# A change to a kernel

A Trainium2 kernel in raw Bass. Each change is traced through the code before it is run; then its result is given, and at the end why.

## The inputs

From the reference program:

~~~python
D_MODEL = 1024
BATCH = 1
SEQ = 512
DEPTH = 1
DEC_BATCH = 8
DEC_SEQ = 1
PAST_LEN = 2048
PAGE_SIZE = 128
HEAD_DIM = 64
N_HEADS = D_MODEL // HEAD_DIM
N_KV = 4
HPG = N_HEADS // N_KV
CMP_STRIDE = 16
CMP_BLOCK = 2 * CMP_STRIDE
CMP_HIDDEN = HEAD_DIM
SEL_BLOCK = 64
N_SELECT = 16
WINDOW = 512
Q_BLOCK = 128
S5_WIDTH = D_MODEL // 2
S5_CH = 16
S5_GROUPS = S5_WIDTH // S5_CH
S5_STATE = 64
D_FF = 4 * D_MODEL
D_Q = N_HEADS * HEAD_DIM
D_KV = N_KV * HEAD_DIM
D_IN = D_Q + 6 * D_KV + 3 * N_HEADS + S5_WIDTH + 2 * D_MODEL
SPLITS = [D_Q, D_Q + 6 * D_KV, D_Q + 6 * D_KV + 3 * N_HEADS, D_Q + 6 * D_KV + 3 * N_HEADS + S5_WIDTH]
EPS = 1e-6
NEG = -1e30
FORCE = 1e4
WIN_CACHE = min(WINDOW, PAST_LEN)
N_PAGES = PAST_LEN // PAGE_SIZE
N_PHYS = DEC_BATCH * N_PAGES + max(1, (DEC_BATCH * N_PAGES) // 4)
kernel_name = 'nsa_s5_gated_hybrid_step'
~~~

The reference program's inputs, by name, type and shape:

~~~text
x_prompt: float32 [1, 512, 1024]
x_sample: float32 [8, 1, 1024]
cache_kv_cmp: float32 [160, 128, 2, 4, 64]
cache_kv_slc: float32 [160, 128, 2, 4, 64]
state_kv_win: float32 [8, 512, 2, 4, 64]
state_s5: float32 [8, 32, 64, 2]
page_table: int32 [8, 16]
norm_mix_pre: float32 [1024]
norm_mix_post: float32 [1024]
norm_mlp_pre: float32 [1024]
norm_mlp_post: float32 [1024]
w_in: float32 [1024, 5168]
cmp_pe_k: float32 [32, 64]
cmp_w1_k: float32 [32, 64, 64]
cmp_w2_k: float32 [64, 64]
cmp_pe_v: float32 [32, 64]
cmp_w1_v: float32 [32, 64, 64]
cmp_w2_v: float32 [64, 64]
s5_a_re: float32 [32, 64]
s5_a_im: float32 [32, 64]
s5_log_dt: float32 [32]
s5_b_re: float32 [32, 64, 16]
s5_b_im: float32 [32, 64, 16]
s5_c_re: float32 [32, 16, 64]
s5_c_im: float32 [32, 16, 64]
s5_d: float32 [512]
s5_w_glu: float32 [512, 512]
s5_b_glu: float32 [512]
w_branch_nsa: float32 [1024, 1024]
w_branch_s5: float32 [512, 1024]
w_out: float32 [1024, 1024]
w_mlp_up: float32 [1024, 4096]
w_mlp_down: float32 [4096, 1024]
~~~

## The kernel

This version passes the check below. Parts that the changes do not touch are left out, as marked.

~~~python
from contextlib import ExitStack
import numpy as np
import concourse.bass as bass
from concourse import mybir
ALU = mybir.AluOpType
ACT = mybir.ActivationFunctionType
AX = mybir.AxisListType.X
F32 = mybir.dt.float32
BF16 = mybir.dt.bfloat16
I32 = mybir.dt.int32
P = 128
D = 1024
KD = D // P
T = 512
TT = T // P
NB = 8
NT = T + NB
HALF = NT // 2
# ... lines 19 to 21 left out
NG, HPG, DH = 4, 4, 64
# ... lines 23 to 28 left out
SELB = 64
# ... lines 30 to 32 left out
G5, N5, C5 = 32, 64, 16
NST = G5 // 2
# ... lines 35 to 51 left out
NS = 3
# ... lines 53 to 125 left out
LANDED = [landed_counts(0), landed_counts(1)]
# ... lines 127 to 162 left out
def build(nc, a):
    with ExitStack() as ctx:
        def sb(name, shape, dt=F32):
            return ctx.enter_context(nc.sbuf_tensor(name, shape, dt))
        def sem(name):
            return ctx.enter_context(nc.semaphore(name))
# ... lines 169 to 172 left out
        hT = sb("hT", [P, KD, NT])
        QO = sb("QO", [P, 2 * KD * NT])
        KVU = sb("KVU", [P, 12 * NT])
# ... lines 176 to 178 left out
        small = sb("small", [P, 1696])
        qT = QO[:, 0:KD * NT].rearrange("p (k t) -> p k t", t=NT)
        oT = QO[:, KD * NT:].rearrange("p (k t) -> p k t", t=NT)
        kT = KVU[:, 0:4 * NT].rearrange("p (k t) -> p k t", t=NT)
        vtm = KVU[:, 4 * NT:4 * NT + 2048].rearrange("p (t c) -> p t c", t=TT)
        uT = KVU[:, 8 * NT:12 * NT].rearrange("p (k t) -> p k t", t=NT)
        ident = consts[:, CO_ID:CO_ID + P]
        used = [0]
        def tiny(n):
            used[0] += n
            assert used[0] <= 1696
            return small[:, used[0] - n:used[0]]
# ... lines 191 to 198 stand in the diff
        bco, apw, upw = pairs5[0:TAU], [(abr, abi)] + pairs5[TAU:2 * TAU - 1], pairs5[2 * TAU - 1:2 * TAU + 7]
        ssq, rstd = tiny(5), tiny(5)
        epsb, zcol = tiny(1), tiny(1)
        sqm = tiny(10).rearrange("p (t m) -> p t m", t=5)
        ssqa, rstda, preload = tiny(5), tiny(5), tiny(1)
        bglu, dvec = tiny(4), tiny(NST)
        h0T, buS, hSs = (tiny(2 * NST * NB).rearrange("p (r b i) -> p r b i", r=2, i=NST) for _ in range(3))
        hSp = tiny(2 * NST).rearrange("p (r i) -> p r i", r=2)
        gtm = tiny(TT * 3 * NH).rearrange("p (t c) -> p t c", t=TT)
        gs8 = tiny(3 * NH)
        gsTs = tiny(NB)
        pos = tiny(1)
        gd = tiny(3)
        dmx, dsm, dinv = tiny(3), tiny(3), tiny(3)
        amx, asm, ainv = tiny(8), tiny(8), tiny(8)
        cmx, csm = tiny(NH), tiny(NH)
        dsb = tiny(1)
        PS = ctx.enter_context(nc.psum_tensor("PS", [P, 8, 512], F32))
        consts_in = sem("consts_in")
        masks_in = sem("masks_in")
        x_in = [sem(f"x_in_{t}") for t in range(TT + 1)]
        gains_in = sem("gains_in")
        gains_full = sem("gains_full")
        gains_ready = sem("gains_ready")
        pages_in = sem("pages_in")
        rows_ready = sem("rows_ready")
        perm_ready = sem("perm_ready")
# ... lines 226 to 232 stand in the diff
        slab_in = [sem(f"slab_in{i}") for i in range(NS)]
        rows_in = [sem(f"rows_in{i}") for i in range(NS)]
        slab_used = sem("slab_used")
        act_ch = sem("act_ch")
# ... lines 237 to 240 left out
        yg_ready = sem("yg_ready")
        root_ready = sem("root_ready")
        xn_ready = sem("xn_ready")
        xnt_full = sem("xnt_full")
# ... lines 245 to 251 stand in the diff
        bb_ready = sem("bb_ready")
        c_in = sem("c_in")
        h0_in = sem("h0_in")
        power_ready = sem("power_ready")
        chunks_ready = sem("chunks_ready")
# ... lines 257 to 367 left out
        ldt2 = QO[0:NST, 3504:3506]
# ... lines 369 to 398 left out
        SA = QO[:, 4160:6209]
# ... lines 400 to 419 left out
        PTA = R[:, 1536:4096].rearrange("p (g c) -> p g c", c=P)
# ... lines 421 to 426 left out
        PP = R[:, 9824:11872].rearrange("p (s r c) -> p s r c", s=2, r=2)
        PTP = R[:, 11872:13920].rearrange("p (s k c) -> p s k c", s=2, k=2)
        VZ = R[:, 0:1024].rearrange("p (g h d) -> p g h d", g=NG, h=HPG)
        PTPC = [R[:, c:c + 512].rearrange("p (g c) -> p g c", g=NG) for c in (14784, 15296, 15808, 1024)]
# ... lines 431 to 433 left out
        RES = [KVU[:, 2 * NT * j:2 * NT * j + 2 * NT].rearrange("p (s t) -> p s t", s=2) for j in range(4)]
# ... lines 435 to 444 left out
        F = R[:, 0:2 * KD * NT].rearrange("p (s k t) -> p s k t", s=2, k=KD)
# ... lines 446 to 474 left out
        def unit_blocks(w):
            kind, c, x = SU[w]
            lo, hi = slice(0, HALF), slice(HALF, NT)
            if w < W_OUT:
                dst = RES[("ga", "gb", "na", "s5").index(kind)]
                return dst[:, 0, lo], dst[:, 0, hi], dst[:, 1, lo], dst[:, 1, hi]
            dst = zo if kind == "out" else F[:, c % 2] if kind == "up" else yacc
# ... lines 482 to 491 left out
        XN_AT = {t: 5 + k + 1 for k, t in enumerate(XN_TILES)}
# ... lines 493 to 534 left out
        def unit_weights(w):
            kind, c, x = SU[w]
            if w < W_OUT:
                n = SLAB[("gate" if kind in ("ga", "gb") else "branch", (x,))]
                at, nk = {"ga": (0, 8), "gb": (2048, 8), "na": (0, 8), "s5": (2048, 4)}[kind]
                S, c0 = slab(n)[:, at:at + 256 * nk].rearrange("p (k c) -> p k c", k=nk), 0
            else:
                n, nk = SLAB[(kind, (x // 2,) if kind == "out" else (c, x // 2))], KD
                S, c0 = slab(n).rearrange("p (k c) -> p k c", k=KD), 2 * P * (x % 2)
# ... lines 544 to 548 left out
        def slab(n):
            return stream[:, n % NS, :]
# ... lines 551 to 558 left out
        def wait_key_buffer(eng, k):
            if k == 0:
                eng.wait_ge(tables_done, 1)
            elif k == 1:
                eng.wait_ge(gp_ready, 1)
                eng.wait_ge(pair_full, U_H0 + 1)
# ... lines 565 to 567 left out
            elif k < 7:
                eng.wait_ge(pair_full, U_Y[3] + 1)
            else:
                eng.wait_ge(kt_ready, k - 2)
        def wait_slab(eng, n):
            if PLAN[n][2]:
                eng.wait_ge(slab_in[n % NS], LANDED[0][n])
            if PLAN[n][3]:
                eng.wait_ge(rows_in[n % NS], LANDED[1][n])
        def pair(u):
            return PS[:, 2 * (u % 2):2 * (u % 2) + 2, :]
        def halves(ap):
            return ap.rearrange("p (h t) -> p h t", h=2)
# ... lines 581 to 583 left out
        CW = [(0, NB, 0, kind) for kind in range(2)]
# ... lines 585 to 608 left out
        def scale_probs(eng, n, i, x, j, c0):
# ... lines 610 to 612 left out
            S = PP[:, n % 2, j, c0:c0 + P * (t + 1)]
# ... lines 614 to 623 left out
        def _(sp):
            sp.dma_start(consts[:, 0:P], a["consts"][:, 0:P]).then_inc(consts_in, 16)
            for t in range(TT):
                sp.dma_start(xtm[:, t, :], a["x_prompt"][0, P * t:P * t + P, :]).then_inc(x_in[t], 16)
            sp.dma_start(xtm[0:NB, TT, :], a["x_sample"].rearrange("b o d -> (b o) d")).then_inc(x_in[TT], 16)
            sp.dma_start(consts[:, P:CO_N], a["consts"][:, P:CO_N]).then_inc(masks_in, 16)
            def small_loads():
                sp.dma_start(dvec[96:128, :], a["s5_d"].rearrange("(i c) -> c i", c=32),
                             allow_slow_non_contiguous=True).then_inc(vec_in, 16)
                sp.dma_start(bglu[:, :], a["s5_b_glu"].rearrange("(k p) -> p k", p=P),
                             allow_slow_non_contiguous=True).then_inc(vec_in, 16)
                sp.dma_start(pages[:, :], a["page_table"].rearrange("b (o n) -> o (b n)", o=1).to_broadcast(
                    [P, NB * N_PAGES])).then_inc(pages_in, 16)
            def state_load():
                sp.wait_ge(xn_ready, TT + 1)
                sp.dma_start(st0, a["state_s5"].rearrange("b (i g) n r -> (b i) (g n r)", g=2)).then_inc(h0_in, 16)
            wq = a["w_in"].rearrange("(k p) c -> p k c", p=P)
            slc = a["cache_kv_slc"].rearrange("n t k g d -> n t (k g d)")
            def compression_weights():
                sp.wait_ge(kt_ready, 4)
                for k, kv in enumerate("kv"):
                    w1 = a[f"cmp_w1_{kv}"].rearrange("(f q s) (e i) h -> f q i (s e) h", f=2, q=4, e=2)
                    pe_ = a[f"cmp_pe_{kv}"].rearrange("(f q s) (e i) -> q i f (s e)", f=2, q=4, e=2)
                    for q in range(4):
                        for f in range(2):
                            col = 64 * (f ^ k)
                            sp.dma_start(w1c[32 * q:32 * q + 32, k, :, col:col + 64], w1[f, q]).then_inc(w1_in, 16)
                            sp.dma_start(peT[32 * q:32 * q + 32, k, f], pe_[q, :, f],
                                         allow_slow_non_contiguous=True).then_inc(w1_in, 16)
                    for half in range(2):
                        sp.dma_start(w2[64 * k:64 * k + 64, 64 * half:64 * half + 64],
                                     a[f"cmp_w2_{kv}"]).then_inc(w1_in, 16)
            def key_loads(*units):
                sp.wait_ge(pages_in, 16)
                for k in units:
                    wait_key_buffer(sp, k)
                    for x in range(0, 8, 2):
                        at = 8 * k + x
                        v = sp.value_load(pages[0:1, at:at + 1], min_val=0, max_val=N_PHYS - 1)
                        sp.dma_start(key_pages(k)[:, x, :], slc[bass.DynSlice(v, 1)].rearrange("o t c -> (o t) c")
                                     [:, 0:256]).then_inc(keys_sp[key_buffer(k)], 16)
            for n, (kind, arg, count, _) in enumerate(PLAN):
                if count == 0:
                    continue
                if n >= NS:
# ... lines 669 to 680 stand in the diff
                        key_loads(2, 3)
                    if arg[0] == C_KV + 2 * KVW:
                        key_loads(4, 5, 6)
                        compression_weights()
                        key_loads(7, 8, 9)
                    if arg[0] == C_GN:
                        key_loads(10, 11, 12, 13)
                elif kind == "q":
                    dst = S.rearrange("p (k h j d) -> p k h j d", k=KD, h=HPG, j=2)
                    for j in range(2):
                        for h in range(HPG):
                            c0 = ((2 * arg[0] + j) * HPG + h) * DH
                            sp.dma_start(dst[:, :, h, j, :], wq[:, :, c0:c0 + DH]).then_inc(done, 16)
                    if n == 1:
                        state_load()
                elif kind == "cmp":
                    for s_ in kv_store:
                        sp.wait_ge(s_, 16)
                    for q in range(4):
                        sp.dma_start(S[32 * q:32 * q + 32, 0:2048], a["kv_cmp_prompt"].rearrange(
                            "o (n q s) k g d -> q (o n) (s k g d)", q=4, s=4)[q]).then_inc(done, 16)
                    key_loads(14, 15)
                elif kind == "winrows":
                    kv, bh = arg
                    dst = S.rearrange("p (b g c) -> p b g c", b=4, g=4)
                    for b4 in range(4):
                        src = a["state_kv_win"][4 * bh + b4 if kv else 2 * b4 + bh].rearrange("(g t) k x d -> t k g (x d)", t=P)[:, kv]
                        sp.dma_start(dst[:, b4], src).then_inc(done, 16)
                elif kind == "vpage":
                    dst = S.rearrange("p (x c) -> p x c", x=16)
# ... lines 711 to 715 left out
                elif kind == "glu":
                    sp.dma_start(S[:, 0:2048].rearrange("p (k c) -> p k c", k=4),
                                 a["s5_w_glu"].rearrange("(k p) c -> p k c", p=P)).then_inc(done, 16)
                elif kind == "gate":
                    dst = S.rearrange("p (w k c) -> p w k c", w=2, c=2 * P)
                    for w in range(2):
                        c0 = C_GM + w * D + 2 * P * arg[0]
                        sp.dma_start(dst[:, w], wq[:, :, c0:c0 + 2 * P]).then_inc(done, 16)
                elif kind == "branch":
                    c0 = 2 * P * arg[0]
                    dst = S[:, 0:2048].rearrange("p (k c) -> p k c", c=2 * P)
                    wn = a["w_branch_nsa"].rearrange("(q j h d) c -> q j d h c", q=2, j=2, h=HPG)
                    for q in range(2):
                        for j in range(2):
                            sp.dma_start(dst[64 * j:64 * j + 64, 4 * q:4 * q + 4, :],
                                         wn[q, j][:, :, c0:c0 + 2 * P]).then_inc(done, 16)
                    sp.dma_start(S[:, 2048:3072].rearrange("p (k c) -> p k c", c=2 * P),
                                 a["w_branch_s5"].rearrange("(k p) c -> p k c", p=P)[:, :, c0:c0 + 2 * P]
                                 ).then_inc(done, 16)
                elif kind == "out":
                    sp.dma_start(S.rearrange("p (k c) -> p k c", c=512),
                                 a["w_out"].rearrange("(k p) c -> p k c", p=P)[:, :, 512 * arg[0]:512 * arg[0] + 512]
                                 ).then_inc(done, 16)
                elif kind == "up":
                    sp.dma_start(S.rearrange("p (k c) -> p k c", c=512),
                                 a["w_mlp_up"].rearrange("(k p) c -> p k c", p=P)
                                 [:, :, D * arg[0] + 512 * arg[1]:D * arg[0] + 512 * arg[1] + 512]).then_inc(done, 16)
                elif kind == "down":
                    sp.dma_start(S.rearrange("p (k c) -> p k c", c=512),
# ... lines 745 to 752 stand in the diff
            def link(ins):
                n_ch[0] += 1
                ins.then_inc(pool_ch, 1)
# ... lines 756 to 761 stand in the diff
                                   allow_slow_non_contiguous=True).then_inc(bld_in, 16)
            pool.wait_ge(unit_ready, 1)
            def square(to, of):
                (vr, vi), (xr, xi) = to, of
                nc.gpsimd.tensor_tensor(tp0, xi, xi, ALU.mult)
# ... lines 767 to 778 left out
            of = (cs, sn)
# ... lines 780 to 812 left out
            for n, (kind, arg, _, count) in enumerate(PLAN):
# ... lines 814 to 816 left out
                b, half = arg
                for c in range(2):
                    pool.indirect_dma_start(
                        slab(n)[:, 2048 * c:2048 * c + 2048], None, cmp_rows, bass.IndirectOffsetOnAxis(
                            ap=row_cmp[:, 4 * b + 2 * half + c:4 * b + 2 * half + c + 1], axis=0)).then_inc(rows_in[n % NS], 16)
# ... lines 822 to 856 left out
            for w in range(W_END, W_END + 4):
                q1, _, u2, u3 = unit_work(w)
# ... lines 859 to 868 left out
        def _(act):
            n_ch = [0]
            def link(ins):
                n_ch[0] += 1
                ins.then_inc(act_ch, 1)
                act.wait_ge(act_ch, n_ch[0])
            def root(c0, c1, rows):
                return nc.scalar.activation(ssq[0:rows, c0:c1], ssq[0:rows, c0:c1], ACT.Sqrt, scale=1.0 / D,
                                            bias=epsb[0:rows, :])
            def input_roots():
                for t, r in enumerate(ROWS):
                    act.wait_ge(x_in[t], 16)
# ... lines 881 to 897 stand in the diff
            nc.scalar.activation(sn, ang2, ACT.Sin)
            nc.scalar.activation(sh, ang2, ACT.Sin, scale=0.5).then_inc(trig_ready, 1)
            for r, name in enumerate(("s5_c_re", "s5_c_im")):
                for g in range(2):
                    act.dma_start(CN[:, r, :, 64 * g:64 * g + 64],
                                  a[name].rearrange("(f g) c n -> (g c) f n", f=4)).then_inc(c_in, 16)
            nc.scalar.activation(R[:, 4096:10240], zcol.to_broadcast([P, 6144]), ACT.Copy).then_inc(gp_zero, 1)
            def chunk_copies(ii):
# ... lines 906 to 908 left out
                for tau in range(TAU):
                    nc.scalar.activation(UC[32 * tau:32 * tau + 32, ii::4, NB:NB + NK],
                                         uT[rows, :, tau:T:TAU], ACT.Copy)
                nc.scalar.activation(UC[0:32, ii::4, 0:NB], uT[rows, :, T:NT], ACT.Copy)
                nc.scalar.activation(UC[96:128, ii::4, NB + NK:UCW], uT[rows, :, T:NT],
                                     ACT.Copy).then_inc(chunks_ready, 1)
            def toeplitz():
                act.wait_ge(lag_ready, 1)
                act.wait_ge(gp_zero, 1)
                for lag in range(TAU):
                    for row in range(TAU - lag):
                        ins = nc.scalar.activation(
                            TO5[32 * row:32 * row + 32, :, 32 * (row + lag):32 * (row + lag) + 32],
                            KPS[32 * (TAU - 1 - lag):32 * (TAU - lag)], ACT.Copy)
                ins.then_inc(toe_ready, 1)
            nkv = 0
            for u, unit in enumerate(UNITS):
                act.wait_ge(pair_full, u + 1)
                kind = unit[0]
                pr = pair(u)
                if kind == "gemm" and unit[4][0] != "gn":
                    to = unit[4]
                    scale = 1.0
                    if to[0] == "u":
                        dst = uT[:, to[1], :]
                    elif to[0] == "q":
                        dst = qT[:, to[1], :]
                        scale = DH ** -0.5
                    elif to[1] > 0 and to[2] < 2:
                        act.wait_ge(kt_ready, 2)
# ... lines 939 to 945 stand in the diff
                    ins = nc.scalar.activation(gsTs[0:3 * NH, :], pr[0:3 * NH, 1, T - HALF:HALF], ACT.Sigmoid)
                elif kind == "tr":
                    c, m = unit[1:]
                    if nkv >= 2:
                        act.wait_ge(kv_store[(nkv - 2) % 4], 16 * ((nkv - 2) // 4 + 1))
                    if c > 0 and m >= 2:
                        dst = vtm[:, :, 256 * (c - 1) + P * (m - 2):256 * (c - 1) + P * (m - 1)]
                    else:
                        dst = kst[:, nkv % 2]
                    nc.scalar.activation(kvs[:, KVW * c + P * m:KVW * c + P * m + P], pr[0:NB, 1, 0:P], ACT.Copy)
                    nc.scalar.activation(dst, pr[:, 0, :].rearrange("p (t c) -> p t c", t=TT),
                                         ACT.Copy).then_inc(pair_free, 1)
# ... lines 958 to 960 left out
                    act.dma_start(out, dst).then_inc(kv_store[nkv % 4], 16)
                    nkv += 1
                    continue
                elif kind == "trg":
                    nc.scalar.activation(gs8[0:NB, :], pr[0:NB, 1, 0:3 * NH], ACT.Copy)
                    ins = nc.scalar.activation(gtm[:, :, :],
                                               pr[:, 0, 0:TT * 3 * NH].rearrange("p (t c) -> p t c", t=TT), ACT.Copy)
                elif kind == "ft":
                    _, ri, q = unit
                    ins = nc.scalar.activation(ET[:, ri, 8 * q:8 * q + 8, :],
                                               pr.rearrange("p h (i c) -> p (h i) c", i=4), ACT.Copy)
                elif kind == "ct":
                    r = unit[1]
# ... lines 974 to 976 left out
                    for g in range(2):
                        rows = slice(64 * g, 64 * g + 64)
                        nc.scalar.activation(C0P[rows, r, :, 16 * g:16 * g + 16], src[rows, g], ACT.Copy,
                                             scale=-1.0 if r else 1.0)
# ... lines 981 to 1011 left out
                if u == U_FT:
                    act.wait_ge(bas_ready, 1)
                    nc.scalar.activation(TAB[:, 0, :, 0:64], BAS[:, 0], ACT.Copy)
                    nc.scalar.activation(TAB[:, 1, :, 0:64], BAS[:, 1], ACT.Copy).then_inc(tab_ready, 1)
# ... lines 1016 to 1029 left out
            def xt_evac(r, w):
# ... lines 1031 to 1033 left out
                bank = 6 + r % 2
                nc.scalar.activation(XTS[r % 8][:, 0:w], PS[:, bank, 0:w], ACT.Copy).then_inc(xt_ready, 1)
# ... lines 1036 to 1041 left out
            for k, b in enumerate(CB):
# ... lines 1043 to 1052 left out
                if k == CS_K:
                    for t in range(TT):
                        act.wait_ge(cs_max, t + 1)
                        nc.scalar.activation(PCP[t], PCP[t], ACT.Exp).then_inc(cs_exp, 1)
            nc.scalar.activation(preload, epsb, ACT.Exp)
            def pt_evac(v):
                act.wait_ge(pt_full, v + 1)
                bank, (kind, x) = PT_BANK[v], PT_KIND[v]
                if kind != "own":
                    x4 = 16 if kind == "win" else 4 * x
                    dst = PTPC[x] if kind == "cmp" else PTA[:, x4:x4 + 4, :]
                    src = PS[:, bank, :].rearrange("p (g c) -> p g c", g=4)
                    if kind == "page":
                        dst = dst.rearrange("p k c -> p (k c)").rearrange("p (b g h) -> p g b h", b=NB, h=HPG)
# ... lines 1067 to 1103 left out
            for n in range(NTK + 3):
                if 2 <= n <= NTK + 1:
# ... lines 1106 to 1110 left out
                    nc.scalar.activation(blocks(m, PTP[:, m % 2, 0, :], P * (t + 1)),
                                         blocks(m, PS[:, 5, :], P * (t + 1)), ACT.Copy).then_inc(at_a, 1)
# ... lines 1113 to 1123 left out
                if n >= 3 and TASKS[n - 3][3] == 1:
                    act.wait_ge(ao_full, n - 2)
                    nx = TASKS[n - 3][4]
                    nc.scalar.activation(out_block(n - 3), PS[:, 7, 0:P * nx].rearrange("p (x c) -> p x c", x=nx),
                                         ACT.Copy).then_inc(ao_free, 1)
            act.wait_ge(ao_free, NTK // 2)
            for m in range(4):
                u = U_GLU + m
                act.wait_ge(pair_full, u + 1)
# ... lines 1133 to 1148 left out
            def row_root(g, t):
# ... lines 1150 to 1153 left out
                nc.scalar.activation(ssqa[0:r, t:t + 1], ssqa[0:r, t:t + 1], ACT.Sqrt, scale=1.0 / D,
                                     bias=epsb[0:r, :]).then_inc(yr_ready, 1)
# ... lines 1156 to 1160 left out
            def copy_product(w, i, to):
                act.wait_ge(pr_full, FULL_AT[w, i])
                nc.scalar.activation(to, product_of(w, i), ACT.Copy).then_inc(pr_copied, 1)
            def store(t):
# ... lines 1165 to 1167 left out
                else:
                    act.dma_start(a["y_sample"].rearrange("b o d -> (b o) d"), x1[0:NB, TT, :]).then_inc(stores, 16)
# ... lines 1170 to 1184 left out
            act.dma_start(x1[:, 0:TT, :], a["x_prompt"].rearrange("o (t p) d -> p (o t) d", p=P)).then_inc(x2_in, 16)
            act.dma_start(x1[0:NB, TT, :], a["x_sample"].rearrange("b o d -> (b o) d")).then_inc(x2_in, 16)
# ... lines 1187 to 1237 left out
        def _(dve):
            n_ch = [0]
            def link(ins):
                n_ch[0] += 1
                ins.then_inc(dve_ch, 1)
                dve.wait_ge(dve_ch, n_ch[0])
            V = nc.vector
            V.memset(zcol, 0.0)
            V.memset(epsb, EPS).then_inc(eps_ready, 1)
            def input_norm():
                def evac(t):
                    for half in range(2):
                        v = 2 * t + half
                        w = ROWS[t]
                        dve.wait_ge(xnt_full, v + 1)
                        V.tensor_tensor(hT[:, 4 * half:4 * half + 4, P * t:P * t + w],
                                        PS[:, 4 + v % 4, 0:4 * w].rearrange("p (k c) -> p k c", k=4),
                                        gT[:, 0, 4 * half:4 * half + 4].unsqueeze(2).to_broadcast([P, 4, w]),
                                        ALU.mult).then_inc(xnt_free, 1)
                for t, r in enumerate(ROWS):
# ... lines 1258 to 1260 left out
                        dve.wait_ge(xnt_full, 2 * (t - 1))
                    V.tensor_scalar(xn[0:r, t % 2, :], xtm[0:r, t, :], rstd[0:r, t:t + 1], None,
                                    ALU.mult).then_inc(xn_ready, 1)
                    if t:
# ... lines 1265 to 1275 stand in the diff
            link(V.tensor_scalar(s5t, s5t, RND, RND, ALU.add, ALU.subtract))
# ... lines 1277 to 1282 stand in the diff
            link(V.tensor_scalar(cs, s5t, -2.0, 1.0, ALU.mult, ALU.add))
            link(V.tensor_tensor(abr, mag, cs, ALU.mult))
            link(V.tensor_tensor(abi, mag, sn, ALU.mult))
            V.tensor_scalar(nabi, abi, -1.0, None, ALU.mult).then_inc(unit_ready, 1)
            link(V.tensor_tensor(den, are, are, ALU.mult))
            link(V.tensor_tensor(s5t, aim, aim, ALU.mult))
# ... lines 1289 to 1292 left out
            link(V.tensor_tensor(cor, s5u, are, ALU.mult))
            link(V.tensor_tensor(s5t, abi, aim, ALU.mult))
            link(V.tensor_tensor(cor, cor, s5t, ALU.add))
            link(V.tensor_tensor(cor, cor, den, ALU.mult))
            link(V.tensor_tensor(coi, abi, are, ALU.mult))
            link(V.tensor_tensor(s5t, s5u, aim, ALU.mult))
# ... lines 1299 to 1310 left out
            for tau in range(TAU):
                CR, CI = (x.unsqueeze(2).to_broadcast([P, NST, C5]) for x in bco[TAU - 1 - tau])
# ... lines 1313 to 1348 left out
            dve.wait_ge(pair_full, U_FT + 1)
# ... lines 1350 to 1386 left out
            for ii in range(4):
# ... lines 1388 to 1394 left out
                if ii >= 2:
                    dve.wait_ge(pair_full, U_Y[ii - 2] + 1)
# ... lines 1397 to 1430 left out
            def masked_queries():
                dve.wait_ge(pair_full, U_Y[2] + 1)
# ... lines 1433 to 1460 left out
            def permute(w):
                if w >= len(CW):
                    return
                k, b, half, kind = CW[w]
# ... lines 1465 to 1586 left out
            V.scalar_tensor_tensor(SEL4[:, 1:NSEL].rearrange("p (x j) -> p x j", x=4),
                                   RK[:, 1:9].unsqueeze(1).to_broadcast([P, 4, 8]), float(TOPK),
                                   GMK.unsqueeze(2).to_broadcast([P, 4, 8]), ALU.is_lt, ALU.mult).then_inc(sel_ready, 1)
# ... lines 1590 to 1597 left out
            for half in range(2):
                S = SA[:, 1024 * half:1024 * half + 1024].rearrange("p (j t) -> p j t", t=SELB)
# ... lines 1600 to 1621 left out
            for n in range(NTK + 2):
                if n < NTK:
                    t, p, h, r, nx = TASKS[n]
                    dve.wait_ge(as_full, n + 1)
                    k, bank = 4 * (n % 2), 2 * (n % 2)
                    S = PS[:, bank:bank + 2, :]
                    if nx == 2:
                        S = S.rearrange("p j (x c) -> p (j x) c", x=2)
                    D_ = S[:, :, P * t:P * t + P]
                    V.tensor_tensor(D_, D_, causal.to_broadcast([P, 2 * nx, P]), ALU.add).then_inc(as_mask, 1)
                    dve.wait_ge(as_mask, n + 1)
                    V.reduce_max(amx[:, k:k + 2 * nx], S[:, :, 0:P * (t + 1)], AX, negate=True).then_inc(as_max, 1)
# ... lines 1634 to 1695 left out
            def row_scale(t):
# ... lines 1697 to 1701 left out
                V.tensor_scalar(xn2[0:r, k % 2, :], x1[0:r, t, :], rstd[0:r, t:t + 1], None,
                                ALU.mult).then_inc(xn_ready, 1)
            def norm_columns(t):
                c0 = TCOL[t]
                if t == TT:
                    dve.wait_ge(xnt_full, XNT_AT[t])
                    V.tensor_tensor(hT[:, :, c0:c0 + NB],
                                    bank_of("n", t, 0)[:, 0:KD * NB].rearrange("p (k c) -> p k c", k=KD),
                                    gT[:, 1, :].unsqueeze(2).to_broadcast([P, KD, NB]), ALU.mult).then_inc(xnt_free, 1)
                    return
                for h in range(2):
                    dve.wait_ge(xnt_full, XNT_AT[t] - 1 + h)
                    V.tensor_tensor(hT[:, 4 * h:4 * h + 4, c0:c0 + P],
                                    bank_of("n", t, h).rearrange("p (k c) -> p k c", k=4),
                                    gT[:, 1, 4 * h:4 * h + 4].unsqueeze(2).to_broadcast([P, 4, P]),
                                    ALU.mult).then_inc(xnt_free, 1)
            dve.wait_ge(ao_free, NTK // 2)
            token_sums(hT, TH).then_inc(th_ready, 1)
# ... lines 1720 to 1763 left out
            def unit(w):
# ... lines 1765 to 1795 left out
            V.tensor_tensor(TH[:, 1], mT[:, 4:8, HALF:NT], TH[:, 0], ALU.subtract).then_inc(tm_ready, 1)
# ... lines 1797 to 1799 left out
            V.tensor_tensor(TH[:, 2], mT[:, 4:8, 0:HALF], TH[:, 1], ALU.subtract).then_inc(tm_ready, 1)
# ... lines 1801 to 1848 left out
            dve.wait_ge(xnt_free, 19)
# ... lines 1850 to 1872 left out
            for w in range(W_END, W_END + 4):
                q1, _, u2, u3 = unit_work(w)
# ... lines 1875 to 1905 left out
            row_gains((1, 2, 1), (1, 3, 1), (1, 4, 1))
            for t in range(2, 5):
                row_add(1, t)
        @block.tensor
        def _(pe):
# ... lines 1911 to 1920 stand in the diff
                        ins = tp(PS[:, 4 + v % 4, r * k:r * k + r],
                                 xn[0:r, t % 2, P * (4 * half + k):P * (4 * half + k) + P], r)
                    ins.then_inc(xnt_full, 1)
            def open_pair(u):
                if u >= 2:
                    pe.wait_ge(pair_free, u - 1)
            def gemm(u, lhs, rhs, w=P):
                n = len(lhs)
                for hf in range(2):
                    for k in range(n):
                        ins = M(pair(u)[0:w, hf, 0:HALF], lhs[k], rhs[k][:, HALF * hf:HALF * hf + HALF],
                                start=(k == 0), stop=(k == n - 1))
                return ins
            def back(u, src, w=P):
                for t in range(TT):
                    tp(pair(u)[:, 0, w * t:w * t + w], src[0:w, P * t:P * t + P], w)
                return tp(pair(u)[0:NB, 1, 0:w], src[0:w, T:NT], w)
            pe.wait_ge(consts_in, 16)
            pe.wait_ge(par_in, 16 * N_PAR)
            pe.wait_ge(nat_ready, 1)
            for k in range(3):
                ins = tp(PS[:, 0, NST * k:NST * k + NST], nat[:, k, :], NST)
# ... lines 1943 to 1950 stand in the diff
                    last_of[SLAB[unit[1]]] = u
            def projection(u, unit):
                open_pair(u)
                kind = unit[0]
                pr = pair(u)
                if kind == "gemm":
                    _, key, m, w, to = unit
# ... lines 1958 to 1960 left out
                    S = slab(n)[:, 0:KD * width].rearrange("p (k c) -> p k c", c=width)
                    ins = gemm(u, [S[:, k, P * m:P * m + w] for k in range(KD)], [hT[:, k, :] for k in range(KD)], w)
                    ins.then_inc(pair_full, 1)
                    return
                if kind == "tr":
                    c, m = unit[1:]
                    src = kT[:, 2 * (c - 1) + m, :] if c > 0 and m < 2 else zst[:, m % 2, :]
                    ins = back(u, src)
                elif kind == "trg":
                    for t in range(TT):
                        tp(pr[:, 0, 48 * t:48 * t + 48], gsT[:, P * t:P * t + P], 48)
                    ins = tp(pr[0:NB, 1, 0:48], gsTs[0:48, :], 48)
                elif kind == "ft":
                    _, ri, q = unit
                    pe.wait_ge(bb_ready, 1)
                    for i in range(8):
                        ins = tp(pr[:, i // 4, P * (i % 4):P * (i % 4) + P], FP[:, ri, 8 * q + i, :])
# ... lines 1978 to 2017 left out
                elif kind == "pos":
                    pe.wait_ge(w1_in, 16 * 36)
                    for s in range(16):
                        f, x = s // 8, s % 8
                        for k in range(2):
                            ins = M(pr[64 * k:64 * k + 64, 0, 0:1], w1c[:, k, x, 64 * (f ^ k):64 * (f ^ k) + 64],
                                    peT[:, k, f, x:x + 1], start=(s == 0), stop=(s == 15))
                ins.then_inc(pair_full, 1)
            def chunk_ends(ii):
# ... lines 2027 to 2032 left out
                for r in range(2):
                    for m in range(4):
                        i = 4 * m + ii
                        ins = M(PS[:, 4 + 2 * r + m // 2, NCOL * (m % 2):NCOL * (m % 2) + NCOL], ET[:, r, i, :],
                                UC[:, i, NB:UCW], start=True, stop=True)
                ins.then_inc(ends_full, 1)
            def key_scores(b):
# ... lines 2040 to 2044 left out
                for dh in range(2):
                    for a4 in range(4):
                        rows = slice(32 * a4, 32 * a4 + 32)
                        for g in range(NG):
                            c0 = 64 * g + 32 * dh
                            ins = M(PS[32 * g:32 * g + 32, 4 + a4, :], QM[rows, 256 * b + c0:256 * b + c0 + 32],
                                    keys[rows, :, c0:c0 + 32], start=(b == 0 and dh == 0),
# ... lines 2052 to 2058 stand in the diff
                if label(unit) in ENDS_BEHIND:
                    chunk_ends(ENDS_BEHIND.index(label(unit)))
                if label(unit) in KEYS_BEHIND:
                    key_scores(KEYS_BEHIND[label(unit)])
            pe.wait_ge(pair_free, UA)
            def compressed_products(t):
# ... lines 2065 to 2069 left out
                for p in range(2):
                    for h in range(HPG):
                        c = 2 * NCP * (HPG * p + h)
                        ins = M(PS[:, 5, c:c + 2 * NCP], qT[:, 4 * p + h, P * t:P * t + P],
                                KCZ[:, p].rearrange("p j n -> p (j n)"), start=True, stop=True)
                ins.then_inc(cs_full, 1)
            def layer1(w):
                k, b, half, kind = CW[w]
                pe.wait_ge(perm_ready, w + 1)
                if k >= 2 and half == 0 and kind == 0:
# ... lines 2080 to 2082 left out
                bank = PS[:, 2 * (k % 2) + kind, :]
                for x in range(8):
                    if b < NB:
                        out = bank.rearrange("p (g c j) -> p c g j", g=4, j=32)[:, 2 * half:2 * half + 2]
# ... lines 2087 to 2102 left out
            def key_t(r):
# ... lines 2104 to 2108 left out
                S = slab(n).rearrange("p (b g c) -> p b g c", b=4, g=4)
# ... lines 2110 to 2177 left out
            M(PS[:, 5, 129:130], PERM, gd[:, 1:2], start=True, stop=True).then_inc(imp_full, 1)
# ... lines 2179 to 2183 left out
            M(PS[:, 5, 0:NSEL], HSUMT2, SEL4, start=True, stop=True).then_inc(selx_full, 1)
# ... lines 2185 to 2237 left out
            def decode_values(kind, bh, q):
# ... lines 2239 to 2251 left out
                S = slab(n).rearrange("p (b g c) -> p b g c", b=4, g=4)
# ... lines 2253 to 2283 left out
            S = slab(n)[:, 0:2048].rearrange("p (k c) -> p k c", k=4)
            for m in range(4):
                open_pair(U_GLU + m)
                ins = gemm(U_GLU + m, [S[:, k, P * m:P * m + P] for k in range(4)], [uT[:, k, :] for k in range(4)])
                ins.then_inc(pair_full, 1)
# ... lines 2289 to 2292 left out
            pe.wait_ge(pair_full, U_GLU + 4)
# ... lines 2294 to 2296 left out
            def wait_bank(*use):
# ... lines 2298 to 2301 left out
                if was[0] == "n":
                    pe.wait_ge(xnt_free, XNT_AT[was[1]] - (was[2] == 0 and was[1] < TT))
# ... lines 2304 to 2354 left out
            def norm_back(t):
                r, k0 = ROWS[t], (XN_AT[t] - 6) % 2
                pe.wait_ge(xn_ready, XN_AT[t])
# ... lines 2358 to 2372 left out
            def unit(w):
# ... lines 2374 to 2433 left out
            pe.wait_ge(xnt_free, XNT_AT[1])
# ... lines 2435 to 2439 left out
            pe.wait_ge(xnt_free, XNT_AT[4])
# ... lines 2441 to 2445 left out
            pe.wait_ge(xnt_free, XNT_AT[3])
# ... lines 2447 to 2517 left out
~~~

## The check

Each version is built for the chip and then run in the instruction-level simulator with its race detector on. The run must end, and the outputs must be finite and agree with the reference within bounds. A version can fail by a data race, a semaphore race, a deadlock, NaN or inf, wrong values, a read of memory that it has not written, or a refusal by the build. The simulator fills memory that was never written with NaN and refuses most reads of bytes that still belong to an earlier tile.

## Change 1, to the kernel above

~~~diff
--- before.py
+++ after.py
@@ -191,8 +191,8 @@
         gT = tiny(2 * KD).rearrange("p (w k) -> p w k", w=2)
         gflat = gT.rearrange("p w k -> p (w k)")
         par3 = tiny(3 * NST)
-        are, aim, ldt = (par3[:, NST * k:NST * k + NST] for k in range(3))
-        dt, mag, ang, ang2, sn, sh, cs, mag4 = (tiny(NST) for _ in range(8))
+        are, aim, dt = (par3[:, NST * k:NST * k + NST] for k in range(3))
+        mag, ang, ang2, sn, sh, cs, mag4 = (tiny(NST) for _ in range(7))
         abr, abi, nabi, den, s5t, s5u, tq0, tq1 = (tiny(NST) for _ in range(8))
         tp0, tp1 = tiny(NST), tiny(NST)
         pairs5 = [(QO[:, c:c + NST], QO[:, c + NST:c + 2 * NST]) for c in range(7680, 8160, 2 * NST)]
@@ -226,7 +226,7 @@
         par_in = sem("par_in")
         nat_ready = sem("nat_ready")
         par_full = sem("par_full")
-        par_ready = sem("par_ready")
+        ldt_in = sem("ldt_in")
         vec_in = sem("vec_in")
         hs_ready = sem("hs_ready")
         bld_in = sem("bld_in")
@@ -245,7 +245,6 @@
         xnt_free = sem("xnt_free")
         pair_full = sem("pair_full")
         pair_free = sem("pair_free")
-        ldt_ready = sem("ldt_ready")
         ang_ready = sem("ang_ready")
         trig_ready = sem("trig_ready")
         unit_ready = sem("unit_ready")
@@ -669,12 +668,14 @@
                     sp.wait_ge(slab_used, n - NS + 1)
                 S = slab(n)
                 done = slab_in[n % NS]
+                if n == 1:
+                    sp.wait_ge(slab_in[0], LANDED[0][0])
+                if n == 2:
+                    small_loads()
                 if kind == "win":
                     c0, w = arg
                     sp.dma_start(S[:, 0:KD * w].rearrange("p (k c) -> p k c", c=w),
                                  wq[:, :, c0:c0 + w]).then_inc(done, 16)
-                    if n == 0:
-                        small_loads()
                     if arg[0] == C_KV:
                         key_loads(0, 1)
                     if arg[0] == C_KV + KVW:
@@ -745,8 +746,7 @@
                                  a["w_mlp_down"].rearrange("(k p) c -> p k c", p=P)
                                  [:, KD * arg[0]:KD * arg[0] + KD, 512 * arg[1]:512 * arg[1] + 512]).then_inc(done, 16)
         ROWS = [P] * TT + [NB]
-        N_PAR = 3
-        NORM_UNITS = [(t, half) for t in range(5) for half in range(2)]
+        N_PAR = 2
         @block.gpsimd
         def _(pool):
             n_ch = [0]
@@ -756,6 +756,7 @@
                 pool.wait_ge(pool_ch, n_ch[0])
             nc.gpsimd.memset(R[:, 10240:14336], 0.0).then_inc(zero_ready, 1)
             nc.gpsimd.memset(C0P, 0.0).then_inc(zero_ready, 1)
+            pool.wait_ge(slab_in[0], LANDED[0][0])
             for r, name in enumerate(("s5_b_re", "s5_b_im")):
                 for g in range(2):
                     pool.dma_start(bld[64 * g:64 * g + 64, r, :, :], a[name].rearrange("(i g) n c -> g n i c", g=2)[g],
@@ -881,17 +882,16 @@
                     link(nc.scalar.activation(junk[0:r, :], xtm[0:r, t, :], ACT.Square,
                                               accum_out=ssq[0:r, t:t + 1]))
                     root(t, t + 1, r).then_inc(root_ready, 1)
+            act.dma_start(ldt2, a["s5_log_dt"].rearrange("(i g) -> i g", g=2)).then_inc(ldt_in, 16)
             for k, name in enumerate(("s5_a_re", "s5_a_im")):
                 act.dma_start(nat[:, k, :], a[name].rearrange("(i g) n -> i (g n)", g=2)).then_inc(par_in, 16)
-            act.dma_start(ldt2, a["s5_log_dt"].rearrange("(i g) -> i g", g=2)).then_inc(par_in, 16)
             for w, name in enumerate(("norm_mix_pre", "norm_mlp_pre")):
                 act.dma_start(gnat[KD * w:KD * w + KD, :], a[name].rearrange("(k p) -> k p", p=P)).then_inc(gains_in, 16)
-            act.wait_ge(par_in, 16 * N_PAR)
+            act.wait_ge(ldt_in, 16)
             nc.scalar.activation(nat[:, 2, :].rearrange("p (g n) -> p g n", g=2),
-                                 ldt2.unsqueeze(2).to_broadcast([NST, 2, N5]), ACT.Copy).then_inc(nat_ready, 1)
-            act.wait_ge(par_ready, 1)
-            nc.scalar.activation(dt, ldt, ACT.Exp).then_inc(ldt_ready, 1)
+                                 ldt2.unsqueeze(2).to_broadcast([NST, 2, N5]), ACT.Exp).then_inc(nat_ready, 1)
             act.wait_ge(eps_ready, 1)
+            nc.scalar.activation(preload, epsb, ACT.Sqrt)
             input_roots()
             act.wait_ge(ang_ready, 1)
             nc.scalar.activation(mag, mag, ACT.Exp)
@@ -939,7 +939,11 @@
                         dst = kT[:, 2 * (to[1] - 1) + to[2], :]
                     else:
                         dst = zst[:, to[2] % 2, :]
-                    ins = nc.scalar.activation(halves(dst), pr[:, :, 0:HALF], ACT.Copy, scale=scale)
+                    if u == 0:
+                        nc.scalar.activation(dst[:, 0:2 * P], pr[:, 0, 0:2 * P], ACT.Copy)
+                        ins = nc.scalar.activation(dst[:, 2 * P:NT], pr[:, 1, 0:NT - 2 * P], ACT.Copy)
+                    else:
+                        ins = nc.scalar.activation(halves(dst), pr[:, :, 0:HALF], ACT.Copy, scale=scale)
                 elif kind == "gemm":
                     nc.scalar.activation(gsT[:, 0:HALF], pr[0:3 * NH, 0, 0:HALF], ACT.Sigmoid)
                     nc.scalar.activation(gsT[:, HALF:T], pr[0:3 * NH, 1, 0:T - HALF], ACT.Sigmoid)
@@ -1265,11 +1269,7 @@
                         evac(t - 1)
                 evac(4)
             dve.wait_ge(par_full, 1)
-            V.tensor_copy(par3, PS[:, 0, 0:3 * NST]).then_inc(par_ready, 1)
-            dve.wait_ge(gains_full, 1)
-            V.tensor_copy(gflat, PS[:, 1, 0:2 * KD]).then_inc(gains_ready, 1)
-            dve.wait_ge(gains_ready, 1)
-            dve.wait_ge(ldt_ready, 1)
+            link(V.tensor_copy(par3, PS[:, 0, 0:3 * NST]))
             V.tensor_tensor(mag, are, dt, ALU.mult)
             link(V.tensor_tensor(ang, aim, dt, ALU.mult))
             link(V.tensor_scalar(s5t, ang, 1.0 / TWO_PI, None, ALU.mult))
@@ -1277,6 +1277,9 @@
             link(V.scalar_tensor_tensor(ang2, s5t, -6.28125, ang, ALU.mult, ALU.add))
             link(V.scalar_tensor_tensor(ang2, s5t, -(TWO_PI - 6.28125), ang2, ALU.mult, ALU.add))
             V.tensor_scalar(ang2, ang2, 3.1415925, -3.1415925, ALU.min, ALU.max).then_inc(ang_ready, 1)
+            dve.wait_ge(gains_full, 1)
+            V.tensor_copy(gflat, PS[:, 1, 0:2 * KD]).then_inc(gains_ready, 1)
+            dve.wait_ge(gains_ready, 1)
             input_norm()
             dve.wait_ge(trig_ready, 1)
             link(V.tensor_tensor(s5t, sh, sh, ALU.mult))
@@ -1911,10 +1914,11 @@
             M = nc.tensor.matmul
             def tp(out, in_, rows=P):
                 return nc.tensor.transpose(out, in_, ident[0:rows, 0:rows])
-            def norm_transposes():
-                for v, (t, half) in enumerate(NORM_UNITS):
-                    r = ROWS[t]
-                    pe.wait_ge(xn_ready, t + 1)
+            def norm_transposes(t):
+                r = ROWS[t]
+                pe.wait_ge(xn_ready, t + 1)
+                for half in range(2):
+                    v = 2 * t + half
                     if v >= 4:
                         pe.wait_ge(xnt_free, v - 3)
                     for k in range(4):
@@ -1943,8 +1947,24 @@
             ins.then_inc(par_full, 1)
             pe.wait_ge(gains_in, 32)
             tp(PS[:, 1, 0:2 * KD], gnat, 2 * KD).then_inc(gains_full, 1)
-            norm_transposes()
+            def first_unit(bank, c0, c1, k0, k1):
+                S = slab(0).rearrange("p (k c) -> p k c", c=512)
+                for k in range(k0, k1):
+                    ins = M(pair(0)[:, bank, 0:c1 - c0], S[:, k, 0:P], hT[:, k, c0:c1], start=(k == 0),
+                            stop=(k == KD - 1))
+                return ins
+            norm_transposes(0)
+            norm_transposes(1)
+            norm_transposes(2)
+            wait_slab(pe, 0)
+            pe.wait_ge(gains_ready, 1)
+            pe.wait_ge(xnt_free, 4)
+            first_unit(0, 0, 2 * P, 0, KD // 2)
+            norm_transposes(3)
+            first_unit(0, 0, 2 * P, KD // 2, KD)
+            norm_transposes(TT)
             pe.wait_ge(xnt_free, 10)
+            first_unit(1, 2 * P, NT, 0, KD).then_inc(pair_full, 1)
             last_of = {}
             for u, unit in enumerate(UNITS):
                 if unit[0] == "gemm":
@@ -2052,7 +2072,8 @@
                                     stop=(b == NB - 1 and dh == 1))
                 ins.then_inc(k_done, 1)
             for u, unit in enumerate(UNITS):
-                projection(u, unit)
+                if u:
+                    projection(u, unit)
                 if u - 1 in last_of.values():
                     pe.wait_ge(pair_full, u)
                     pe.sem_inc(slab_used, 1)
~~~

### Trace

1. The diff, hunk by hunk.
- `ldt` goes; `dt` becomes the third 16-column slice of `par3`, and seven tiny names remain.
- Semaphores `par_ready` and `ldt_ready` go; `ldt_in` comes.
- SP: before slab 1 it waits for `slab_in[0]`; `small_loads()` moves from n=0 to n=2.
- `N_PAR` is 2; `NORM_UNITS` goes.
- Pool waits for `slab_in[0]` before the `bld` loads.
- ACT: the `ldt2` load gets its own semaphore, Exp writes `nat[:, 2, :]`, the `dt` Exp goes, and a Sqrt into `preload` is added.
- ACT evacuation for u=0 is split 256/264.
- DVE: the `par3` copy is linked, and the gains copy follows the angle chain.
- PE: `norm_transposes(t)` is per tile, `first_unit` fills banks 0 and 1, and the loop skips `projection` for u=0.

2. Who writes `dt` before its first read? ACT waits `ldt_in` 16, the only DMA on it, and writes Exp of `ldt2`, broadcast to [16, 2, 64], into `nat[:, 2, :]`, incrementing `nat_ready`. PE waits `par_in` 32 (two DMAs of 16) and `nat_ready` 1, then transposes k=0,1,2 into `PS[:, 0, 0:48]`. DVE waits `par_full`, copies 48 columns into `par3`, and `link` waits for that copy. `V.tensor_tensor(mag, are, dt, ...)` comes after. Exp commutes with broadcast and transpose, so the value is the same as before.

3. Waits removed from ACT: `par_in` and `par_ready`. The second also ordered PE's read of `nat` before ACT's Square into `junk`. Could `junk` cover `nat`? The addresses are in omitted lines. The old order never held `junk` back for PE's read of `gnat`, since `gains_full` was not among ACT's waits. That only shows `gnat` is apart from `junk`; for `nat` the printed lines show no overlap. This point stays slightly open.

4. Sqrt into `preload`: it reads `epsb` after `eps_ready` 1, which DVE's memset increments. The output is a legal [P, 1] slot whose value nobody is seen to read. Closed.

5. SP order. n=0: slab 0 is issued. n=1: wait for `LANDED[0][0]`, q loads, then `state_load` waits `xn_ready` 5. n=2: `small_loads`, then slab 2. Can anything up to `xn_ready` 5 need the small loads? DVE needs `par_full`, `gains_full`, `root_ready` and `xnt_full`; PE needs consts, par, `nat_ready`, gains, `xn_ready` and `xnt_free`. ACT needs `ldt_in`, x and eps. None of these is `vec_in` or `pages_in`.
If slab 0 were the `C_KV` slab, `key_loads(0, 1)` at n=0 would wait `pages_in` before its load. But `key_loads(1)` waits `pair_full` of `U_H0`, a unit that comes after the u projections in `UNITS`, so a `C_KV` slab at n=0 would already have blocked the slabs behind it. Slab 0 therefore carries something else, evidently the 512-wide u columns. At n=2 the small loads precede any key load in that same iteration. No cycle is seen.

6. Pool waits on `slab_in[0]` at slab 0's count. Could slab 3's increments satisfy it instead? Slab 3 is issued after `slab_used` 1, which PE gives after having waited for slab 0 in full. The increments of slab 0 all come first, so the threshold always means that slab 0 has landed. SP's own wait stands before slab 3's issue in its queue.

7. PE and DVE handshake, first trips. DVE writes xn0, then xn1, then evac(0) (`xnt_full` 1, 2). t=2: it waits `xnt_full` 2, writes xn2, then evac(1) (`xnt_full` 3, 4). PE transposes tiles 0 and 1 (v=0..3, banks 4..7) with no free wait. Tile 2 waits `xn_ready` 3, with v=4 needing `xnt_free` 1 and v=5 needing 2, both from evac(0). Next come slab 0, `gains_ready` 1 and `xnt_free` 4 (evac(1)). Nothing DVE does through evac(1) needs more of PE. Tile 3 needs `xn_ready` 4, and DVE needs only `xnt_full` 4 for it; v=6,7 need free 3 and 4. The last tile needs `xn_ready` 5 after evac(2), with v=8,9 needing free 5 and 6, which evac(2) reaches as its second half gives 6. DVE's evac(3) uses `xnt_full` 7, 8 and evac(4) 9, 10. PE then waits `xnt_free` 10. No deadlock.

8. Does `first_unit` read a written `hT`? Bank 0 reads columns 0:256, k=0..3 then 4..7; `xnt_free` 4 covers both halves of tiles 0 and 1. Bank 1 reads 256:520, all written at free 10. The gains scaling is inside those evacuations.

9. Banks 0 and 1 still hold the par and gains transposes. DVE's `par3` copy has completed by its link before the gains copy is issued, and the latter increments `gains_ready`. PE waits for it before the first matmul into bank 0. Both readers of the two banks are done, so there is neither a collision nor an overwrite.

10. Accumulation in bank 0 is interrupted by transposes of tile 3. Those go to banks 6 and 7 (v=6, 7). The Trainium skill's PSUM page says a start clears written-bits only for the bank and quadrants it writes, so bank 0's partial sum stays valid. k=4 continues with start False and k=7 stops. Bank 1 starts at k=0. Widths 256 and 264 fit in 512.

11. Evacuation for u=0: ACT waits `pair_full` 1, placed on the last bank-1 matmul. The skill's TensorE page says matmuls complete in program order, so bank 0 is done too. `dst[:, 0:256]` takes bank 0 and `dst[:, 256:520]` takes bank 1's 264 columns. The scale is dropped; it is 1.0 for a u unit. `ins` is the second copy, so the free signal covers both on ACT's in-order queue.

12. Skipping `projection(0)` drops `open_pair(0)` (no wait for u<2), the slab wait (made by `wait_slab(pe, 0)`) and one `pair_full`, given by `first_unit`. The counts for u=1 onward are unchanged. `last_of` still names slab 0's last unit. Whether the omitted lookup lines keep state set at u=0 is not printed.

13. The angle chain moved ahead of the gains copy writes `s5t`, `ang`, `ang2` and `mag`. ACT reads `mag` and `ang2` after `ang_ready` and its roots, as before. `trig_ready` is still waited for after `input_norm`.

14. Weighing: the riskiest new access is the bank-0 matmul started before normalisation ends, closed by `gains_ready` and `xnt_free` 4. The remaining doubt is the unseen placement of `junk` and `nat`. A pass is forecast.

Verdict before the run: it passes the check (chance of passing: 84 in 100).

### Result

The version passed the check. It also gave the right result on a Trainium2 chip.

## Why change 1 passed

A near version read memory that it had not written, or went out of bounds:

~~~text
RuntimeError: Attempt to read data for sbuf tensor small (id: 16) accessed memory that's uninitialized
~~~

From that version to this one:

~~~diff
--- before.py
+++ after.py
@@ -192,6 +192,6 @@
         gflat = gT.rearrange("p w k -> p (w k)")
         par3 = tiny(3 * NST)
-        are, aim, ldt = (par3[:, NST * k:NST * k + NST] for k in range(3))
-        dt, mag, ang, ang2, sn, sh, cs, mag4 = (tiny(NST) for _ in range(8))
+        are, aim, dt = (par3[:, NST * k:NST * k + NST] for k in range(3))
+        mag, ang, ang2, sn, sh, cs, mag4 = (tiny(NST) for _ in range(7))
         abr, abi, nabi, den, s5t, s5u, tq0, tq1 = (tiny(NST) for _ in range(8))
         tp0, tp1 = tiny(NST), tiny(NST)
~~~

The easiest place to break was the new home of `dt`. The change removes `nc.scalar.activation(dt, ldt, ACT.Exp)`, the only printed writer of the old `dt` slot, so `dt` must name bytes that something else fills. It does: `are, aim, dt = (par3[:, NST * k:NST * k + NST] for k in range(3))` makes it columns 32 to 47 of `par3`. ACT writes Exp of the broadcast `ldt2` into `nat[:, 2, :]`, PE transposes it into `PS[:, 0, 32:48]`, and `link(V.tensor_copy(par3, PS[:, 0, 0:3 * NST]))` lands it before `V.tensor_tensor(mag, are, dt, ALU.mult)`.

The near version kept `ldt` as that third slice and `dt` as a separate `tiny(NST)`. With the Exp into `dt` gone, nothing printed wrote that slot. Its message names sbuf tensor `small`, where `tiny` allocates; the reading instruction is not named, but it is likely that `mag` product. The rule, from the message and the check's text, is that bytes must be written before they are read.

The early start of the first unit holds through `pe.wait_ge(gains_ready, 1)`, `pe.wait_ge(xnt_free, 4)` and, for the second bank, `pe.wait_ge(xnt_free, 10)`.

The trace in hindsight. The forecast was right. Step 2 decided it: it asked who writes `dt` and followed the Exp through `nat`, the transpose and the linked copy, the very point where the near version failed. Step 3 is right that the removed `par_ready` wait "also ordered PE's read of `nat` before ACT's Square into `junk`": DVE still waits for `par_full`, but before its Squares ACT no longer waits for anything behind it. Only the overlap was open, and the race-detected pass settles that for the simulator. Step 5 rested on left-out lines and a guess for slab 0's kind ("evidently the 512-wide u columns"), and step 12 left the omitted lookup lines open; the pass shows that neither hid a fault, though it does not print those lines.

To carry over. When a change moves a computation upstream and deletes the instruction that wrote a buffer, check that each remaining reader's name now points at bytes the new path writes, and that the copy is waited for.
